# A change to a kernel

A Trainium2 kernel in raw Bass. Each change is traced through the code before it is run; then its result is given, and at the end why.

## The inputs

From the reference program:

~~~python
D_MODEL = 2048
BATCH = 1
SEQ = 256
DEPTH = 1
DEC_BATCH = 8
DEC_SEQ = 4
PAST_LEN = 2048
PAGE_SIZE = 128
D_CONF = D_MODEL
CONF_WIDTH = 31
D_SC = D_MODEL
SC_WIDTH = 3
N_PEER_HEADS = 8
N_KEYS = 128
N_EXPERTS = N_KEYS * N_KEYS
TOPK = 16
D_QUERY = D_MODEL // N_PEER_HEADS
D_SUBKEY = D_QUERY // 2
PEER_BLOCK = 128
ALPHA = (2.0 * DEPTH) ** 0.25
BETA = (8.0 * DEPTH) ** -0.25
LN_EPS = 1e-5
N_IN_COLS = 2 * D_CONF + 3 * D_SC + 2 * D_MODEL
IN_SPLITS = (D_CONF, 2 * D_CONF, 2 * D_CONF + D_SC, 2 * D_CONF + 2 * D_SC,
             2 * D_CONF + 3 * D_SC, 2 * D_CONF + 3 * D_SC + D_MODEL)
kernel_name = 'conformer_shortconv_peer_hybrid_step'
_drawn_inputs = setup_inputs
def setup_inputs(seed: int = 0) -> dict:
    key = jax.random.key(seed)
    ks = jax.random.split(key, 25)
    D = D_MODEL
    L = DEPTH
    def nrm(k, shape, s):
        return jax.random.normal(k, shape, jnp.float32) * s
    return {
        'x_prompt': nrm(ks[0], (BATCH, SEQ, D), 1.0),
        'x_sample': nrm(ks[1], (DEC_BATCH, DEC_SEQ, D), 1.0),
        'state_conv_a': nrm(ks[2], (L, DEC_BATCH, CONF_WIDTH - 1, D_CONF), 0.5),
        'state_conv_b': nrm(ks[3], (L, DEC_BATCH, SC_WIDTH - 1, D_SC), 0.5),
        'c_prompt': nrm(ks[4], (BATCH, D), 1.0),
        'c_sample': nrm(ks[5], (DEC_BATCH, D), 1.0),
        'w_mod': nrm(ks[6], (L, D, 6 * D), 0.1 * D ** -0.5),
        'b_mod': nrm(ks[7], (L, 6 * D), 0.01),
        'w_in': nrm(ks[8], (L, D, N_IN_COLS), D ** -0.5),
        'conv_a_w': nrm(ks[9], (L, CONF_WIDTH, D_CONF), CONF_WIDTH ** -0.5),
        'conv_a_b': nrm(ks[10], (L, D_CONF), 0.01),
        'ln_a_g': 1.0 + nrm(ks[11], (L, D_CONF), 0.02),
        'ln_a_b': nrm(ks[12], (L, D_CONF), 0.02),
        'w_a_out': nrm(ks[13], (L, D_CONF, D), D_CONF ** -0.5),
        'conv_b_w': nrm(ks[14], (L, SC_WIDTH, D_SC), SC_WIDTH ** -0.5),
        'w_b_out': nrm(ks[15], (L, D_SC, D), D_SC ** -0.5),
        'w_o': nrm(ks[16], (L, D, D), BETA * D ** -0.5),
        'ln1_g': 1.0 + nrm(ks[17], (L, D), 0.02),
        'ln1_b': nrm(ks[18], (L, D), 0.02),
        'w_q': nrm(ks[19], (L, D, N_PEER_HEADS * D_QUERY), D ** -0.5),
        'sub_keys': nrm(ks[20], (L, N_PEER_HEADS, 2, N_KEYS, D_SUBKEY), D_SUBKEY ** -0.5),
        'peer_u': nrm(ks[21], (L, N_EXPERTS, D), D ** -0.5),
        'peer_v': nrm(ks[22], (L, N_EXPERTS, D), BETA),
        'ln2_g': 1.0 + nrm(ks[23], (L, D), 0.02),
        'ln2_b': nrm(ks[24], (L, D), 0.02),
    }
def setup_inputs(seed=0):
    import zlib
    import numpy as np
    out = dict(_drawn_inputs(seed))
    spreads = {}
    factors = {'conv_a_b': 3.774, 'ln_a_g': 3.44, 'ln_a_b': 3.709, 'ln2_g': 2.885, 'ln2_b': 2.837}
    for name, (base, spread) in spreads.items():
        noise = np.random.default_rng([zlib.crc32(name.encode()), seed]).standard_normal(out[name].shape)
        drawn = base * np.exp(spread * noise) if base else spread * noise
        out[name] = __import__('jax').numpy.asarray(drawn.astype(out[name].dtype))
    for name, factor in factors.items():
        out[name] = (out[name] * factor).astype(out[name].dtype)
    return out
~~~

## The kernel

This version passes the check below. Parts that the changes do not touch are left out, as marked.

~~~python
from contextlib import ExitStack
import concourse.bass as bass
from concourse import mybir
F32 = mybir.dt.float32
F32R = mybir.dt.float32r
U32 = mybir.dt.uint32
ALU = mybir.AluOpType
ACT = mybir.ActivationFunctionType
AX = mybir.AxisListType
P = 128
D = 2048
NCH = D // P
SEQ, DEC_B, DEC_T = 256, 8, 4
TS = DEC_B * DEC_T
N = SEQ + TS
WA, WB = 31, 3
HA, HB = WA - 1, WB - 1
HEADS, NKEYS, TOPK = 8, 128, 16
ALPHA = 2.0 ** 0.25
EPS = 1e-5
GC = 4
NG = NCH // GC
UNITS = 8
RING = 4
# ... lines 25 to 42 stand in the diff
TILES = [(0, 7), (8, 9), (10, 17)]
STEPS = 18
SAMPLES = 1
ROWS = [P, TS, P]
SCORE_ROUNDS = [(0, 8), (8, 8), (16, 2)]
def at_least(eng, sem, value):
    if isinstance(value, int):
        if value > 0:
            eng.wait_ge(sem, value)
    else:
        eng.wait_ge(sem, value)
def at_least_apart(eng, sem, value):
    at_least(eng, sem, value)
    if not isinstance(value, int):
        eng.nop(nofuse=True)
class Chain:
    def __init__(self, eng, sem):
        self.eng, self.sem, self.n = eng, sem, 0
# ... lines 61 to 72 left out
def hybrid_step(nc, x_prompt, x_sample, state_a, state_b, c_prompt, c_sample, w_mod, b_mod, w_in,
# ... lines 74 to 76 left out
    with ExitStack() as ctx:
        base = 16512
        def at(name, offset, shape, dt=F32):
            return nc.alloc_sbuf_tensor_at(name, shape, dt, offset=base + offset)
        def sem(name):
            return ctx.enter_context(nc.semaphore(name))
        R = NCH * N * 4
        xT = at("xT", 0, [P, NCH, N])
        ybT = at("ybT", R, [P, NCH, N])
# ... lines 86 to 93 left out
        M0 = 178176
# ... lines 95 to 100 left out
        modT = at("modT", M0 + 23040, [P, 6 * NCH, NMC])
        par = at("par", M0 + 26496, [P, NCH, NROW])
        ident = at("ident", M0 + 29952, [P, P])
        ones = at("ones", M0 + 30464, [P, P])
        siluC = at("siluC", 176128, [P, NCH, NM])
        mean = at("mean", M0 + 31552, [P, N])
        rstd = at("rstd", M0 + 32704, [P, N])
        tail = at("tail", M0 + 31552, [P, GC, 96])
# ... lines 109 to 123 stand in the diff
        sampleM = at("sampleM", M0 + 8192, [P, GC, DEC_B, DEC_T])
        keyT = at("keyT", M0, [P, 2 * HEADS, P])
        outA = at("outA", 124928 + 8192, [HA + TS, D])
        outB = at("outB", 159744, [HB + TS, D])
# ... lines 128 to 168 left out
        ps = ctx.enter_context(nc.psum_tensor("ps", [P, 8, 512], F32))
        xScratch = nc.dram_tensor("x_scratch", (P, NCH * N), F32, kind="Internal").ap()
        tailScratch = nc.dram_tensor("tail_scratch", (P, NCH * 96), F32, kind="Internal").ap()
        loaded_par = sem("loaded_par")
        loaded_x = sem("loaded_x")
        loaded_state = sem("loaded_state")
        const_ready = sem("const_ready")
        pool_chain = sem("pool_chain")
# ... lines 177 to 183 stand in the diff
        x_saved = sem("x_saved")
        x_back = sem("x_back")
        rest_in = [sem(f"rest_in{k}") for k in range(MRING)]
        rest_pair = sem("rest_pair")
# ... lines 188 to 194 stand in the diff
        act_hi = sem("act_hi")
        act_lo = sem("act_lo")
        conv_done = sem("conv_done")
# ... lines 198 to 201 left out
        v_chain = sem("v_chain")
        a_chain = sem("a_chain")
        x_scaled = sem("x_scaled")
# ... lines 205 to 222 left out
        scores_out = sem("scores_out")
# ... lines 224 to 243 left out
        w_mod_v = w_mod.rearrange("(k p) n -> p k n", p=P)
# ... lines 245 to 248 left out
        def bank_set(c):
            return 4 * (c % 2) if isinstance(c, int) else (c & 1) * 4
        def group(c, lo=0, hi=N):
            return ps[:, bass.ds(bank_set(c), 4), lo:hi]
        def raw_count(c, u):
# ... lines 254 to 277 stand in the diff
                for u in range(UNITS):
# ... lines 279 to 284 stand in the diff
                for q in range(NQ):
                    in_group(g, q)
            for w, src in enumerate(tails_w):
                def out_group(i):
                    for u in range(UNITS):
                        at_least_apart(sp, lo_ready, UNITS * (C_OUT + NG * w + i) + u - RING + 1)
                        sp.dma_start(raw[:, u % RING], src[:, 2 * u:2 * u + 2, bass.ds(i * 512, 512)])\
                          .then_inc(raw_in[u % RING], 16)
                out_group(0)
                if w == 2:
                    sp.wait_ge(gates_done, 1)
                    sp.dma_start(keyRaw[:, :, :], sub_keys.rearrange("h s n k -> n (h s) k")).then_inc(key_in, 16)
                with sp.Fori(1, NG) as i:
                    out_group(i)
            sp.wait_ge(lo_ready, UNITS * (C_OUT + 4 * NG))
            sp.dma_start(lnG[:, :], ln2_g.broadcast_to((P, D))).then_inc(ln_in, 16)
            sp.dma_start(lnB[:, :], ln2_b.broadcast_to((P, D))).then_inc(ln_in, 16)
            for t in range(3):
                sp.wait_ge(y_ready, t + 1)
                dst = y_sample if t == SAMPLES else y_prompt[t // 2 * P:(t // 2 + 1) * P, :]
                sp.dma_start(dst, fin[0:ROWS[t], :]).then_inc(y_out, 16)
            sp.wait_ge(y_out, 48)
        @block.gpsimd
        def _(pool):
            nc.gpsimd.memset(ident[:, :], 0.0).then_inc(pool_chain, 1)
            pool.wait_ge(pool_chain, 1)
            nc.gpsimd.affine_select(out=ident[:, :], in_=ident[:, :], compare_op=ALU.not_equal, fill=1.0,
# ... lines 312 to 317 stand in the diff
            pool.dma_start(xScratch, xT[:, :, :].rearrange("p a b -> p (a b)")).then_inc(x_saved, 16)
            pool.wait_ge(x_saved, 16)
            def rest_unit(v):
                col = (FIRST + v // UNITS) * 512
                k = 2 * (v % UNITS)
                at_least(pool, rest_pair, (v - MRING) // 2 + 1)
# ... lines 324 to 330 stand in the diff
                               tail[:, :, :].rearrange("p a b -> p (a b)")).then_inc(tail_saved, 16)
            pool.wait_ge(rest_pair, REST * UNITS // 2)
            pool.wait_ge(mod_folded, NMOD)
            pool.dma_start(xT[:, :, :].rearrange("p a b -> p (a b)"), xScratch).then_inc(x_back, 16)
            pool.dma_start(new_a_sample[:, 0:HA - DEC_T, :],
                           state_a.rearrange("(b r) d -> b r d", r=HA)[:, DEC_T:HA, :]).then_inc(state_out, 16)
            pool.wait_ge(tail_saved, 16 * NG)
            pool.wait_ge(psum_free, NIN)
# ... lines 339 to 341 left out
            pool.dma_start(new_a_prompt, outA[0:HA, :]).then_inc(new_out, 16)
            pool.dma_start(new_a_sample[:, HA - DEC_T:HA, :], outA[HA:HA + TS, :]).then_inc(new_out, 16)
            pool.dma_start(new_b_prompt, outB[0:HB, :]).then_inc(new_out, 16)
            for b in range(DEC_B):
                r = HB + DEC_T * b + DEC_T - HB
                pool.dma_start(new_b_sample[b, :, :], outB[r:r + HB, :]).then_inc(new_out, 16)
            pool.wait_ge(new_out, 16 * (3 + DEC_B))
            nc.gpsimd.iota(iota[:, :], pattern=[[1, NCAND]], base=0, channel_multiplier=0).then_inc(const_ready, 1)
# ... lines 350 to 367 left out
            pool.wait_ge(act_lo, 16)
# ... lines 369 to 371 left out
            pool.wait_ge(scores_out, 1 + len(SCORE_ROUNDS))
# ... lines 373 to 376 left out
            pool.wait_ge(idxv_ready, STEPS)
            for k in range(TOPK):
                gather_v(STEPS - 1, 1, k)
# ... lines 380 to 440 stand in the diff
                    out = ps[:, 4 * par_ + n, 0:N]
                    for kk in range(2):
                        kc = 2 * u + kk
                        wh = wH[:, u % RING, kk, n * P:(n + 1) * P]
                        wl = wL[:, u % RING, kk, n * P:(n + 1) * P]
                        nc.tensor.matmul(out, wh, actH[:, kc, :], start=(kc == 0), stop=False,
                                         skip_group_check=True)
                        nc.tensor.matmul(out, wh, actL[:, kc, :], start=False, stop=False,
                                         skip_group_check=True)
# ... lines 450 to 495 stand in the diff
                    for n in range(GC):
                        mm = nc.tensor.matmul(ps[NM * n:NM * (n + 1), bank, 0:N], ones[:, 0:NM],
                                              src[:, GC * g + n, :], start=(g == 0), stop=(g == NG - 1),
                                              skip_group_check=True)
                if NG - 1 in quarters:
                    mm.then_inc(parts_done, 1)
            def fold_sum(n, bank, parts, done):
                pe.wait_ge(parts_out, n)
                nc.tensor.matmul(ps[:, bank, 0:N], ones[:, :], parts[:, :], start=True, stop=True).then_inc(done, 1)
            def product(w, hooks=None):
                def out_group(i, par_):
                    c = C_OUT + NG * w + i
                    pe.wait_ge(psum_free, c - 1)
                    for u in range(UNITS):
                        if u % 2 == 0:
                            pe.wait_ge(act_lo, 4 * (w + 1) + u // 2 + 1)
# ... lines 512 to 521 left out
            def side(jobs, m, bank):
                for c in range(NCH):
                    last = nc.tensor.transpose(ps[0:m, bank + c // GC, (c % GC) * P:(c % GC + 1) * P],
# ... lines 525 to 559 left out
            def score(s, bank):
                at_ = (s % 2) * 2 * NKEYS
                for side_ in range(2):
                    o = at_ + side_ * NKEYS
                    if TILES[SAMPLES][0] <= s <= TILES[SAMPLES][1]:
                        for r in range(4):
                            hs = 2 * (2 * r + s - TILES[SAMPLES][0]) + side_
                            mm = nc.tensor.matmul(ps[32 * r:32 * r + TS, bank, o:o + NKEYS], cyT[:, hs, SEQ:N],
                                                  keyT[:, hs, :], start=True, stop=True)
                    else:
                        t, h = (0, s) if s < HEADS else (1, s - TILES[2][0])
                        hs = 2 * h + side_
                        mm = nc.tensor.matmul(ps[:, bank, o:o + NKEYS], cyT[:, hs, t * P:(t + 1) * P],
# ... lines 573 to 579 left out
            def turn_u2(t):
                for c in range(NCH):
                    src = ybT[:, c, 0:P] if t <= SAMPLES else ybT[:, c, P:2 * P]
                    last = nc.tensor.transpose(ps[:, c // GC, (c % GC) * P:(c % GC + 1) * P], src, ident[:, :])
                last.then_inc(u2_ready, 1)
            turn_u2(0)
            for rnd, (first, count) in enumerate(SCORE_ROUNDS):
                pe.wait_ge(scores_out, rnd + 1)
                for s in range(first, first + count):
                    mm = score(s, 4 + (s - first) // 2)
# ... lines 590 to 601 left out
            def add_experts(s, first):
                for k in range(TOPK):
                    pe.wait_ge(diag_ready, TOPK * s + k + 1)
                    pe.wait_ge(v_in[k % 4], 16 * (4 * s + k // 4 + 1))
                    for n in range(4):
                        mm = nc.tensor.matmul(ps[:, 4 + n, :], diag[:, k, :], vRing[:, k % 4, n * 512:(n + 1) * 512],
                                              start=(first and k == 0), stop=True, skip_group_check=True)
                    mm.then_inc(v_done, 1)
            for t, (a, b) in enumerate(TILES):
                if t == SAMPLES + 1:
                    pe.wait_ge(fs_ready, 1)
                    for n in range(4):
                        mm = nc.tensor.matmul(ps[0:TS, 4 + n, :], fold[:, :], fin[:, n * 512:(n + 1) * 512],
                                              start=True, stop=True)
                    mm.then_inc(folded, 1)
# ... lines 617 to 621 left out
                if t < 2:
                    pe.wait_ge(dot_done, TOPK * (b + 1))
                    if t + 1 == SAMPLES:
                        pe.wait_ge(rep_ready, 3)
                    turn_u2(t + 1)
                add_experts(b, False)
# ... lines 628 to 636 stand in the diff
            def weights(c, u):
# ... lines 638 to 660 stand in the diff
                if ORDER[q] in (A_VAL, H_IN, B_GATE):
# ... lines 662 to 669 stand in the diff
                    out, f = tmp[:, :, :], ACT.Copy
                else:
                    gate = sgA if ORDER[q] == GATE_A else sgB
                    out, f = gate[:, bass.ds(g * GC, GC), :], ACT.Sigmoid
                nc.scalar.activation(out, group(c), f).then_inc(psum_free, 1)
            def keep_conv(g):
                at_least_apart(act, conv_done, g + 1)
                nc.scalar.activation(cyT[:, bass.ds(g * GC, GC), :], acc[:, :, :], ACT.Copy).then_inc(conv_kept, 1)
            def in_groups(g, first):
                for q in range(NQ):
                    c = NQ * g + q
                    for u in range(UNITS):
                        if u == 3:
                            if q > 0:
# ... lines 684 to 690 stand in the diff
                            if not first:
                                at_least_apart(act, tail_saved, 16 * g)
                            at_least_apart(act, psum_free, NQ * g + 4)
# ... lines 694 to 700 left out
                            nc.scalar.activation(
                                tail[:, :, 96 - TS:96].rearrange("p n (b t) -> p n b t", b=DEC_B),
                                cbS[:, :, :, HB:HB + DEC_T], ACT.Copy).then_inc(tail_ready, 1)
# ... lines 704 to 843 left out
            def step(s, par_, first=False):
# ... lines 845 to 849 left out
                for k in range(TOPK):
                    if not first:
                        at_least_apart(act, v_done, TOPK * (s - 1) + k + 1)
                    nc.scalar.activation(diag[:, k, :], ident[:, :], ACT.Copy,
                                         scale=wts[:, par_, k:k + 1]).then_inc(diag_ready, 1)
# ... lines 855 to 870 left out
        def _(dve):
            chain = Chain(dve, v_chain)
            V = nc.vector
            def copy_round(r, outs):
                dve.wait_ge(turned, r + 1)
                for n, (out, src) in enumerate(outs):
                    i = V.tensor_copy(out, src)
                    if n < len(outs) - 1:
# ... lines 879 to 915 stand in the diff
                c0, c1 = sc * NCH, sh * NCH
                part = slice(GC * k, GC * k + GC)
                for c in range(GC * k, GC * k + GC):
                    chain.link(V.tensor_scalar(ybT[:, c, 0:SEQ], src[:, c, 0:SEQ], modT[:, c0 + c, 0:1],
                                               modT[:, c1 + c, 0:1], ALU.mult, ALU.add))
                by = modT[:, c0 + GC * k:c0 + GC * k + GC, 1:NMC].unsqueeze(3).broadcast_to((P, GC, DEC_B, DEC_T))
                off = modT[:, c1 + GC * k:c1 + GC * k + GC, 1:NMC].unsqueeze(3).broadcast_to((P, GC, DEC_B, DEC_T))
                out = tokens4(ybT[:, part, SEQ:N])
                chain.link(V.tensor_tensor(out, tokens4(src[:, part, SEQ:N]), by, ALU.mult))
                chain.all()
                V.tensor_tensor(out, out, off, ALU.add).then_inc(src_ready, 1)
            def split_low_part(n, k, src):
                part = slice(GC * k, GC * k + GC)
                dve.wait_ge(act_hi, 4 * n + k + 1)
                V.tensor_tensor(actL[:, part, :], src[:, part, :], actH[:, part, :].bitcast(F32),
                                ALU.subtract).then_inc(act_lo, 1)
# ... lines 932 to 951 stand in the diff
                at_ = modT[:, m * GC:(m + 1) * GC, :]
                V.tensor_tensor(at_, at_, group(c, FCOL, FCOL + NMC), ALU.add).then_inc(mod_out, 1)
            def weights(c, u):
# ... lines 955 to 968 stand in the diff
                    at_least_apart(dve, psum_free, c + 1)
                    return
                toP, toS, h = (gluP, gluS, HA) if ORDER[q] == A_VAL else (cbP, cbS, HB)
                chain.link(V.tensor_tensor(toP[:, :, h:h + SEQ], group(c, 0, SEQ), tmp[:, :, 0:SEQ], ALU.mult))
# ... lines 973 to 1032 left out
            def in_groups(g, first=False, last=False):
                tap = 0
                for q in range(NQ):
                    c = NQ * g + q
# ... lines 1037 to 1045 stand in the diff
                            if n == LATE - 1:
                                taps_done()
                        if q == 2 and u == 1:
# ... lines 1049 to 1051 left out
                        if (q, u) in (own_units if last else spread) and tap < WA:
                            if tap == 0 and not first:
                                at_least_apart(dve, conv_kept, g)
                            conv_tap(tap)
                            tap += 1
# ... lines 1057 to 1063 stand in the diff
                for u in range(AHEAD):
                    weights(C_OUT + NG * w, u)
            def product(w, evac, hooks=None):
# ... lines 1067 to 1241 left out
            def route(s, par_):
                take_scores(s)
                candidates()
                choose(par_)
            def constants():
                dve.wait_ge(const_ready, 6)
# ... lines 1248 to 1253 left out
            def first_candidates():
                dve.wait_ge(scores_out, 1)
# ... lines 1256 to 1261 left out
            for i in range(NG):
                for u in range(AHEAD if i == 0 else 0, UNITS):
                    weights(C_OUT + 3 * NG + i, u)
                    if (i, u) in hooks:
# ... lines 1266 to 1273 stand in the diff
                    V.scalar_tensor_tensor(out=row, in0=row, scalar=1.0, in1=ps[:, 0:4, :].rearrange("p b n -> p (b n)"),
                                           op0=ALU.mult, op1=ALU.mult,
                                           accum_out=dots[:, par_, k:k + 1]).then_inc(dot_done, 1)
                    if k == 0 and not first:
# ... lines 1278 to 1285 stand in the diff
                chain.link(V.tensor_tensor(ex[:, :], ex[:, :], gel[:, :], ALU.mult))
                chain.all()
                V.tensor_scalar(wts[:, par_, :], ex[:, :], exInv[:, :], None, ALU.mult).then_inc(wts_ready, 1)
                at_least_apart(dve, wts_ready, s + 1)
                at_least_apart(dve, idxv_ready, s + 1)
            def take_sum(t):
                m = ROWS[t]
                dve.wait_ge(v_done, TOPK * (TILES[t][1] + 1))
# ... lines 1294 to 1353 left out
    rows = lambda a: a.reshape(-1, a.shape[-1])
    b_mod = np.asarray(inputs["b_mod"])
# ... lines 1356 to 1378 left out
    for name, shape in outs:
# ... lines 1380 to 1385 left out
~~~

## The check

Each version is built for the chip and then run in the instruction-level simulator with its race detector on. The run must end, and the outputs must be finite and agree with the reference within bounds. A version can fail by a data race, a semaphore race, a deadlock, NaN or inf, wrong values, a read of memory that it has not written, or a refusal by the build. The simulator fills memory that was never written with NaN and refuses most reads of bytes that still belong to an earlier tile. The race detector takes semaphore waits and drains, with what follows from them, as order. Queue order serves between TensorE's matmuls and transposes, except in the row-tile case below; on another engine it does not order a compute instruction's write after an earlier compute instruction's read, whatever the distance. It also counts as data races, when nothing orders them, two engines on one PSUM bank and 32-partition quadrant, reads included; two matmuls from different row tiles of one tiling mode into one bank and quadrant; and two Pool instructions in which different Q7 cores both read or both write the same 16 partitions, the cores being counted from each operand's start partition. A wait on an engine's compute instruction covers its earlier compute instructions. Most reads of SBUF or PSUM bytes last written under another tensor's name are refused, padding included.

## Change 1, to the kernel above

~~~diff
--- before.py
+++ after.py
@@ -25,18 +25,20 @@
 NMOD = 6 * NG
 FIRST = 2 * NG
 REST = NMOD - FIRST
-MQ = 4
+FRING = 6
 MRING = 4
 MCOL, FCOL = 288, 416
 NM = 32
 NQ = 7
+COLS_FIRST = [NG * which + k for k in range(NG) for which in (1, 0)]
+REST_AT = {c: r for r, c in enumerate([2, 3, 4, 5] + [NQ * g + q for g in range(1, NG) for q in range(4)])}
 A_GATE, A_VAL, C_GATE, H_IN, B_GATE, GATE_A, GATE_B = 1, 0, 3, 4, 2, 5, 6
 ORDER = [A_GATE, A_VAL, C_GATE, H_IN, B_GATE, GATE_A, GATE_B]
 NIN = NQ * NG
 SH1, SC1, G1, SH2, SC2, G2 = range(6)
-R_WA, R_WB, R_BA, R_AG, R_AB, R_1G, R_1B, R_MOD, R_C = 0, 31, 34, 35, 36, 37, 38, 39, 45
-NROW = 45 + 1 + DEC_B
 NMC = 1 + DEC_B
+R_C, R_WA, R_WB, R_BA, R_AG, R_AB, R_1G, R_1B, R_MOD = 0, 9, 40, 43, 44, 45, 46, 47, 48
+NROW = NMC + 45
 BLOCKS = [(0, 1, 16), (1, 1, 8), (2, 2, 5), (4, 4, 3), (8, 8, 1)]
 NCAND = sum(r * n for _, r, n in BLOCKS)
 LOWEST = -3.4e38
@@ -109,15 +111,16 @@
         wAg = at("wAg", M0 + 33856, [P, GC, WA])
         wBg = at("wBg", M0 + 34368, [P, GC, WB + 1])
         sel = at("sel", M0 + 34432, [P, NMC])
-        modRing = at("modRing", 5 * R, [P, UNITS, 2, 512])
+        modRing = [at(f"modRing{k}", o, [P, 2, 512])
+                   for k, o in enumerate([4 * R + 4096 * i for i in range(4)] + [M0, M0 + 4096])]
         modZ = at("modZ", M0 + 13824, [P, 2, 512])
         restRing = at("restRing", 0, [P, MRING, 2, 512])
         restZ = [at("restZ0", 173568, [P, GC, P]), at("restZ1", 16384, [P, GC, P])]
         xRaw = at("xRaw", 159744, [P, 2, D])
         parRaw = at("parRaw", 124928, [NROW, D])
         xsRaw = at("xsRaw", 124928 + 8192, [TS, D])
-        stARaw = at("stARaw", R, [4 * HA, 2, D])
-        stBRaw = at("stBRaw", 2 * R, [DEC_B * HB, D])
+        stARaw = at("stARaw", 159744, [4 * HA, 2, D])
+        stBRaw = at("stBRaw", 124928 + 8192, [DEC_B * HB, D])
         tails = at("tails", M0 + 13824, [P, NCH, 96])
         modB = at("modB", M0 + 9216, [P, NCH, NMC])
         keyRaw = at("keyRaw", 124928, [P, 2 * HEADS, P])
@@ -177,7 +180,11 @@
         turned = sem("turned")
         turned_out = sem("turned_out")
         mod_begun = sem("mod_begun")
-        mod_in = [sem(f"mod_in{k}") for k in range(UNITS)]
+        mod_in = [sem(f"mod_in{k}") for k in range(FRING)]
+        loaded_c = sem("loaded_c")
+        c_turned = sem("c_turned")
+        silu_ready = sem("silu_ready")
+        mod_pair = sem("mod_pair")
         mod_copied = sem("mod_copied")
         mod_folded = sem("mod_folded")
         raw_in = [sem(f"raw_in{k}") for k in range(RING)]
@@ -188,7 +195,6 @@
         hi_ready = sem("hi_ready")
         lo_ready = sem("lo_ready")
         mm_unit = sem("mm_unit")
-        mod_unit = sem("mod_unit")
         mod_out = sem("mod_out")
         psum_free = sem("psum_free")
         src_ready = sem("src_ready")
@@ -254,24 +260,19 @@
             return 16 * (2 * c + u // RING + 1)
         @block.sync
         def _(sp):
-            rows = [(conv_a_w, R_WA, WA), (conv_b_w, R_WB, WB), (conv_a_b, R_BA, 1), (ln_a_g, R_AG, 1),
-                    (ln_a_b, R_AB, 1), (ln1_g, R_1G, 1), (ln1_b, R_1B, 1), (b_mod, R_MOD, 6),
-                    (c_prompt, R_C, 1), (c_sample, R_C + 1, DEC_B)]
+            for src, r, n in [(c_prompt, R_C, 1), (c_sample, R_C + 1, DEC_B)]:
+                sp.dma_start(parRaw[r:r + n, :], src).then_inc(loaded_c, 16)
+            sp.dma_start(xRaw[:, :, :], x_prompt.rearrange("(t p) d -> p t d", p=P)).then_inc(loaded_x, 16)
+            sp.dma_start(xsRaw[:, :], x_sample).then_inc(loaded_x, 16)
+            rows = [(b_mod, R_MOD, 6), (conv_a_w[0:16, :], R_WA, 16), (conv_a_w[16:WA, :], R_WA + 16, WA - 16),
+                    (conv_b_w, R_WB, WB), (conv_a_b, R_BA, 1), (ln_a_g, R_AG, 1),
+                    (ln_a_b, R_AB, 1), (ln1_g, R_1G, 1), (ln1_b, R_1B, 1)]
             for src, r, n in rows:
                 sp.dma_start(parRaw[r:r + n, :], src).then_inc(loaded_par, 16)
-            def mod_units(c):
-                for u in range(UNITS):
-                    at_least_apart(sp, mod_unit, UNITS * (c - 1) + u + 1)
-                    sp.dma_start(modRing[:, u], w_mod_v[:, 2 * u:2 * u + 2, bass.ds(c * 512, 512)])\
-                      .then_inc(mod_in[u], 16)
-            sp.dma_start(xRaw[:, :, :], x_prompt.rearrange("(t p) d -> p t d", p=P)).then_inc(loaded_x, 16)
-            sp.dma_start(xsRaw[:, :], x_sample).then_inc(loaded_x, 16)
-            mod_units(0)
-            mod_units(1)
-            sp.dma_start(stARaw[:, :, :], state_a.rearrange("(h q) d -> q h d", h=2)).then_inc(loaded_state, 16)
-            sp.dma_start(stBRaw[:, :], state_b).then_inc(loaded_state, 16)
-            with sp.Fori(2, FIRST) as c:
-                mod_units(c)
+            def load_states():
+                sp.wait_ge(turned, 4)
+                sp.dma_start(stARaw[:, :, :], state_a.rearrange("(h q) d -> q h d", h=2)).then_inc(loaded_state, 16)
+                sp.dma_start(stBRaw[:, :], state_b).then_inc(loaded_state, 16)
             def in_group(g, q):
                 c = NQ * g + q
                 col = ORDER[q] * D + g * 512
@@ -279,6 +280,8 @@
                     at_least_apart(sp, lo_ready, UNITS * c + u - RING + 1)
                     sp.dma_start(raw[:, u % RING], w_in_v[:, 2 * u:2 * u + 2, bass.ds(col, 512)])\
                       .then_inc(raw_in[u % RING], 16)
+                    if isinstance(g, int) and c == 0 and u == RING - 1:
+                        load_states()
             for q in range(NQ):
                 in_group(0, q)
             with sp.Fori(1, NG) as g:
@@ -312,6 +315,15 @@
                                     base=0, pattern=[[-1, P]], channel_multiplier=1).then_inc(const_ready, 1)
             nc.gpsimd.memset(ones[:, :], 1.0).then_inc(const_ready, 1)
             nc.gpsimd.memset(siluC[:, :, NMC:NM], 0.0).then_inc(const_ready, 1)
+            def first_unit(v):
+                col = COLS_FIRST[v // UNITS] * 512
+                k = 2 * (v % UNITS)
+                at_least(pool, mod_pair, (v - FRING) // 2 + 1)
+                pool.dma_start(modRing[v % FRING][:, :, :], w_mod_v[:, k:k + 2, col:col + 512])\
+                    .then_inc(mod_in[v % FRING], 16)
+            for v in range(FIRST * UNITS):
+                first_unit(v)
+            pool.wait_ge(mod_pair, FIRST * UNITS // 2)
             nc.gpsimd.memset(gluP[:, :, 0:HA], 0.0).then_inc(const_ready, 1)
             nc.gpsimd.memset(cbP[:, :, 0:HB], 0.0).then_inc(const_ready, 1)
             pool.wait_ge(x_scaled, 1)
@@ -324,7 +336,7 @@
                 pool.dma_start(restRing[:, v % MRING], w_mod_v[:, k:k + 2, col:col + 512])\
                     .then_inc(rest_in[v % MRING], 16)
             for g in range(NG):
-                for v in range(MQ * UNITS * g, MQ * UNITS * (g + 1)):
+                for v in range(4 * UNITS * g, 4 * UNITS * (g + 1)):
                     rest_unit(v)
                 pool.wait_ge(tail_ready, g + 1)
                 pool.dma_start(tailScratch[:, g * GC * 96:(g + 1) * GC * 96],
@@ -380,61 +392,55 @@
             pool.wait_ge(state_out, 16)
         @block.tensor
         def _(pe):
-            pe.wait_ge(const_ready, 5)
-            n_turned = [0]
-            def turn_round(parts):
-                r = n_turned[0]
-                at_least(pe, turned_out, r - 1)
+            pe.wait_ge(const_ready, 3)
+            pe.wait_ge(loaded_c, 32)
+            for k in range(NCH):
+                last = nc.tensor.transpose(ps[:, 4, 16 * k:16 * k + NMC], parRaw[0:NMC, k * P:(k + 1) * P],
+                                           ident[0:NMC, 0:NMC])
+            last.then_inc(c_turned, 1)
+            def turn_round(r, set_, parts, half=0):
                 for n in range(GC):
                     for src, at_ in parts(n):
-                        k, m = src.shape[0], src.shape[1]
-                        last = nc.tensor.transpose(ps[:, 4 * (r % 2) + n, at_:at_ + k], src, ident[0:k, 0:k])
+                        k = src.shape[0]
+                        last = nc.tensor.transpose(ps[:, set_ + n, half + at_:half + at_ + k], src, ident[0:k, 0:k])
                 last.then_inc(turned, 1)
-                n_turned[0] += 1
             def cols(g, n):
                 return slice((GC * g + n) * P, (GC * g + n + 1) * P)
-            pe.wait_ge(loaded_par, 160)
-            for g in range(NG):
-                turn_round(lambda n: [(parRaw[:, cols(g, n)], 0)])
             pe.wait_ge(loaded_x, 32)
             for g in range(NG):
-                turn_round(lambda n: [(xRaw[:, 0, cols(g, n)], 0), (xRaw[:, 1, cols(g, n)], P),
-                                      (xsRaw[:, cols(g, n)], SEQ)])
-            pe.wait_ge(mod_begun, 10)
-            def mod_group(c, par_):
-                at_least(pe, mod_copied, c - 1)
-                for u in range(UNITS):
-                    pe.wait_ge(mod_in[u], 16 * (c + 1))
-                    for kk in range(2):
-                        kc = 2 * u + kk
-                        q = NM * (kc % 4)
-                        mm = nc.tensor.matmul(ps[q:q + NM, 4 * par_, :], siluC[:, kc, :], modRing[:, u, kk, :],
+                at_least(pe, turned_out, g)
+                turn_round(g, 0, lambda n: [(xRaw[:, 0, cols(g, n)], 0), (xRaw[:, 1, cols(g, n)], P),
+                                            (xsRaw[:, cols(g, n)], SEQ)])
+            pe.wait_ge(loaded_par, 144)
+            for g in range(NG):
+                pe.wait_ge(turned_out, 4 + g)
+                turn_round(4 + g, 0, lambda n: [(parRaw[:, cols(g, n)], 0)])
+            def turn_states(g):
+                turn_round(8 + g, 4, lambda n: [(stARaw[:, 0, cols(g, n)], 0), (stARaw[:, 1, cols(g, n)], 4 * HA),
+                                                (stBRaw[:, cols(g, n)], 8 * HA)], 256 * (g % 2))
+            def mod_group(j):
+                bank = 4 + 2 * (j % 2)
+                if j == 0:
+                    pe.wait_ge(silu_ready, 1)
+                at_least(pe, mod_copied, j - 1)
+                for p in range(UNITS // 2):
+                    for v in (UNITS * j + 2 * p, UNITS * j + 2 * p + 1):
+                        pe.wait_ge(mod_in[v % FRING], 16 * (v // FRING + 1))
+                    for kc in range(4 * p, 4 * p + 4):
+                        at_ = NM * (kc % 4)
+                        mm = nc.tensor.matmul(ps[at_:at_ + NM, bank, :], siluC[:, kc, :],
+                                              modRing[(UNITS * j + kc // 2) % FRING][:, kc % 2, :],
                                               start=(kc < 4), stop=(kc >= NCH - 4), skip_group_check=True)
-                    mm.then_inc(mod_unit, 1)
-            def mod_fold(c, par_):
-                pe.wait_ge(mod_copied, c + 1)
-                at_least(pe, mod_out, c - 1)
+                    mm.then_inc(mod_pair, 1)
+            def mod_fold(j):
+                pe.wait_ge(mod_copied, j + 1)
+                at_least(pe, mod_out, j - 1)
+                if j == 0:
+                    pe.wait_ge(mod_begun, 9)
                 for n in range(GC):
-                    mm = nc.tensor.matmul(ps[:, 4 * par_ + 1, NMC * n:NMC * (n + 1)],
-                                          modZ[:, par_, n * P:(n + 1) * P], sel[:, :], start=True, stop=True)
+                    mm = nc.tensor.matmul(ps[:, 5 + 2 * (j % 2), NMC * n:NMC * (n + 1)],
+                                          modZ[:, j % 2, n * P:(n + 1) * P], sel[:, :], start=True, stop=True)
                 mm.then_inc(mod_folded, 1)
-            pe.wait_ge(turned_out, 8)
-            mod_group(0, 0)
-            mod_group(1, 1)
-            mod_fold(0, 0)
-            mod_fold(1, 1)
-            pe.wait_ge(mod_out, 2)
-            pe.wait_ge(loaded_state, 32)
-            for g in range(NG):
-                turn_round(lambda n: [(stARaw[:, 0, cols(g, n)], 0), (stARaw[:, 1, cols(g, n)], 4 * HA),
-                                      (stBRaw[:, cols(g, n)], 8 * HA)])
-            pe.wait_ge(turned_out, 12)
-            for c in range(2, FIRST):
-                mod_group(c, c % 2)
-                if c > 2:
-                    mod_fold(c - 1, (c - 1) % 2)
-            mod_fold(FIRST - 1, 1)
-            pe.wait_ge(mod_out, FIRST)
             def weight_unit(c, par_, u):
                 pe.wait_ge(lo_ready, UNITS * c + u + 1)
                 for n in range(GC):
@@ -450,46 +456,78 @@
                         mm = nc.tensor.matmul(out, wl, actH[:, kc, :], start=False, stop=(kc == NCH - 1),
                                               skip_group_check=True)
                 mm.then_inc(mm_unit, 1)
-            def rest_units(r, p, set_):
-                m = FIRST + r
-                if p == 0:
-                    pe.wait_ge(mod_copied, m if r % MQ == 0 else m - 1)
+            def same_set(c, of):
+                return max((x for x in of if x < c and x % 2 == c % 2), default=None)
+            def rest_units(c, p):
+                r = REST_AT[c]
+                if p == 0 and (b := same_set(c, REST_AT)) is not None:
+                    pe.wait_ge(mod_copied, FIRST + REST_AT[b] + 1)
                 for v in (UNITS * r + 2 * p, UNITS * r + 2 * p + 1):
                     pe.wait_ge(rest_in[v % MRING], 16 * (v // MRING + 1))
                 for n in range(GC):
                     for kc in range(4 * p, 4 * p + 4):
                         at_ = NM * (kc % 4)
                         slot = (UNITS * r + kc // 2) % MRING
-                        mm = nc.tensor.matmul(ps[at_:at_ + NM, set_ + n, MCOL:MCOL + P], siluC[:, kc, :],
+                        mm = nc.tensor.matmul(ps[at_:at_ + NM, bank_set(c) + n, MCOL:MCOL + P], siluC[:, kc, :],
                                               restRing[:, slot, kc % 2, n * P:(n + 1) * P],
                                               start=False, stop=(kc >= NCH - 4), skip_group_check=True)
                 mm.then_inc(rest_pair, 1)
-            def rest_fold(r, set_):
-                m = FIRST + r
-                pe.wait_ge(mod_copied, m + 1)
-                pe.wait_ge(mod_out, m if r % MQ == 0 else m - 1)
+            def rest_fold(c):
+                r = REST_AT[c - 1]
+                pe.wait_ge(mod_copied, FIRST + r + 1)
+                if (b := same_set(c - 1, REST_AT)) is not None:
+                    pe.wait_ge(mod_out, FIRST + REST_AT[b] + 1)
                 for n in range(GC):
-                    mm = nc.tensor.matmul(ps[:, set_ + n, FCOL:FCOL + NMC], restZ[r % 2][:, n, :], sel[:, :],
+                    mm = nc.tensor.matmul(ps[:, bank_set(c) + n, FCOL:FCOL + NMC], restZ[r % 2][:, n, :], sel[:, :],
                                           start=False, stop=True, skip_group_check=True)
                 mm.then_inc(mod_folded, 1)
-            def in_group(g, q):
-                c = NQ * g + q
+            def in_group(c):
                 at_least(pe, psum_free, c - 1)
-                if 2 <= q < MQ + 2:
-                    pe.wait_ge(mod_copied, FIRST + MQ * g + q - 1)
-                if 3 <= q < MQ + 3:
-                    pe.wait_ge(mod_out, FIRST + MQ * g + q - 2)
+                if c - 2 in REST_AT:
+                    pe.wait_ge(mod_copied, FIRST + REST_AT[c - 2] + 1)
+                if c - 3 in REST_AT:
+                    pe.wait_ge(mod_out, FIRST + REST_AT[c - 3] + 1)
                 for u in range(UNITS):
-                    if c == 0 and u % 2 == 0:
-                        pe.wait_ge(act_lo, u // 2 + 1)
                     weight_unit(c, c % 2, u)
-                    if q < MQ and u % 2 == 0:
-                        rest_units(MQ * g + q, u // 2, bank_set(c))
-                    if 1 <= q <= MQ and u == 5:
-                        rest_fold(MQ * g + q - 1, bank_set(c))
-            for g in range(NG):
-                for q in range(NQ):
-                    in_group(g, q)
+                    if c in REST_AT and u % 2 == 0:
+                        rest_units(c, u // 2)
+                    if c - 1 in REST_AT and u == 5:
+                        rest_fold(c)
+            def early_units(k):
+                pe.wait_ge(act_lo, k + 1)
+                weight_unit(0, 0, 2 * k)
+                weight_unit(0, 0, 2 * k + 1)
+            mod_group(0)
+            mod_group(1)
+            mod_fold(0)
+            mod_group(2)
+            mod_fold(1)
+            mod_group(3)
+            mod_fold(2)
+            pe.wait_ge(turned_out, 8)
+            early_units(0)
+            mod_group(4)
+            mod_fold(3)
+            mod_group(5)
+            mod_fold(4)
+            early_units(1)
+            mod_group(6)
+            mod_fold(5)
+            mod_group(7)
+            mod_fold(6)
+            mod_fold(7)
+            pe.wait_ge(mod_out, FIRST)
+            pe.wait_ge(loaded_state, 32)
+            turn_states(0)
+            turn_states(1)
+            early_units(2)
+            early_units(3)
+            pe.wait_ge(turned_out, 10)
+            turn_states(2)
+            turn_states(3)
+            pe.wait_ge(turned_out, 12)
+            for c in range(1, NIN):
+                in_group(c)
             def channel_sum(src, bank, ready, count, quarters=range(NG)):
                 for g in quarters:
                     pe.wait_ge(ready, count + g + 1)
@@ -628,9 +666,11 @@
         @block.scalar
         def _(act):
             chain = Chain(act, a_chain)
-            act.wait_ge(turned_out, 4)
-            act.wait_ge(const_ready, 5)
-            nc.scalar.activation(siluC[:, :, 0:NMC], par[:, :, R_C:R_C + NMC], ACT.Silu).then_inc(mod_begun, 1)
+            act.wait_ge(const_ready, 3)
+            act.wait_ge(c_turned, 1)
+            nc.scalar.activation(siluC[:, :, 0:NMC],
+                                 ps[:, 4, 0:256].rearrange("p (k r) -> p k r", r=16)[:, :, 0:NMC],
+                                 ACT.Silu).then_inc(silu_ready, 1)
             def split_part(k, src):
                 nc.scalar.activation(actH[:, GC * k:GC * k + GC, :], src[:, GC * k:GC * k + GC, :],
                                      ACT.Copy).then_inc(act_hi, 1)
@@ -638,23 +678,39 @@
                 act.wait_ge(raw_in[u % RING], raw_count(c, u))
                 at_least_apart(act, mm_unit, UNITS * c + u - RING + 1)
                 nc.scalar.activation(wH[:, u % RING], raw[:, u % RING], ACT.Copy).then_inc(hi_ready, 1)
-            def mod_copy(c, par_):
-                at_least(act, mod_folded, c - 1)
-                at_least_apart(act, mod_unit, UNITS * (c + 1))
-                nc.scalar.activation(modZ[:, par_, :], ps[:, 4 * par_, :], ACT.Copy).then_inc(mod_copied, 1)
-            for c in range(FIRST):
-                mod_copy(c, c % 2)
-            for k in range(4):
+            def mod_copy(j):
+                at_least(act, mod_folded, j - 1)
+                act.wait_ge(mod_pair, UNITS // 2 * (j + 1))
+                nc.scalar.activation(modZ[:, j % 2, :], ps[:, 4 + 2 * (j % 2), :], ACT.Copy).then_inc(mod_copied, 1)
+            def early_split(k):
                 act.wait_ge(src_ready, k + 1)
                 split_part(k, ybT)
-            nc.scalar.activation(xT[:, :, :], xT[:, :, :], ACT.Copy, scale=ALPHA).then_inc(x_scaled, 1)
-            act.wait_ge(mod_unit, UNITS * FIRST)
-            def rest_copy(g, q):
-                r = MQ * g + q
+            mod_copy(0)
+            weights(0, 0)
+            weights(0, 1)
+            mod_copy(1)
+            mod_copy(2)
+            mod_copy(3)
+            early_split(0)
+            weights(0, 2)
+            weights(0, 3)
+            mod_copy(4)
+            mod_copy(5)
+            early_split(1)
+            weights(0, 4)
+            weights(0, 5)
+            mod_copy(6)
+            mod_copy(7)
+            early_split(2)
+            weights(0, 6)
+            early_split(3)
+            weights(0, 7)
+            def rest_copy(c):
+                r = REST_AT[c]
                 m = FIRST + r
                 act.wait_ge(mod_copied, m)
                 act.wait_ge(mod_folded, m - 1)
-                nc.scalar.activation(restZ[r % 2][:, :, :], group(NQ * g + q, MCOL, MCOL + P), ACT.Copy)\
+                nc.scalar.activation(restZ[r % 2][:, :, :], group(c, MCOL, MCOL + P), ACT.Copy)\
                     .then_inc(mod_copied, 1)
             def evacuate(g, q):
                 c = NQ * g + q
@@ -662,8 +718,8 @@
                     return
                 act.wait_ge(mm_unit, UNITS * (c + 1))
                 at_least_apart(act, psum_free, c)
-                if q < MQ:
-                    rest_copy(g, q)
+                if c in REST_AT:
+                    rest_copy(c)
                 if ORDER[q] == A_GATE:
                     out, f = tmp[:, :, :], ACT.Sigmoid
                 elif ORDER[q] == C_GATE:
@@ -684,7 +740,10 @@
                                 evacuate(g, q - 1)
                             elif not first:
                                 evacuate(g - 1, NQ - 1)
-                        weights(c, u)
+                        if c > 0:
+                            weights(c, u)
+                        if c == 1 and u == 1:
+                            nc.scalar.activation(xT[:, :, :], xT[:, :, :], ACT.Copy, scale=ALPHA).then_inc(x_scaled, 1)
                         if q == 2 and u == 2 and not first:
                             keep_conv(g - 1)
                         if q == 5 and u == 5:
@@ -879,37 +938,33 @@
                         chain.link(i)
                         chain.all()
                 i.then_inc(turned_out, 1)
-            def bset(r):
-                return slice(4 * (r % 2), 4 * (r % 2) + 4)
             for g in range(NG):
-                copy_round(g, [(par[:, GC * g:GC * g + GC, :], ps[:, bset(g), 0:NROW])])
-            dve.wait_ge(turned_out, 4)
+                copy_round(g, [(xT[:, GC * g:GC * g + GC, :], ps[:, 0:4, 0:N])])
+            for g in range(NG):
+                copy_round(4 + g, [(par[:, GC * g:GC * g + GC, :], ps[:, 0:4, 0:NROW])])
+            dve.wait_ge(turned_out, 8)
             for s in range(6):
                 V.tensor_scalar(modT[:, s * NCH:(s + 1) * NCH, :],
                                 par[:, :, R_MOD + s:R_MOD + s + 1].broadcast_to((P, NCH, NMC)),
                                 1.0 if s in (SC1, G1, SC2, G2) else 0.0, None, ALU.add).then_inc(mod_begun, 1)
             V.tensor_tensor(sel[:, :], ident[:, 0:NMC], ident[:, NM:NM + NMC], ALU.add).then_inc(mod_begun, 1)
             for r in range(2, 4):
-                dve.wait_ge(mod_begun, 6 + r)
+                dve.wait_ge(mod_begun, 5 + r)
                 V.tensor_tensor(sel[:, :], sel[:, :], ident[:, NM * r:NM * r + NMC], ALU.add).then_inc(mod_begun, 1)
-            dve.wait_ge(mod_begun, 10)
-            for g in range(NG):
-                copy_round(4 + g, [(xT[:, GC * g:GC * g + GC, :], ps[:, bset(g), 0:N])])
-            def pre_mod(c, par_):
-                at_least_apart(dve, mod_folded, c + 1)
-                at_ = modT[:, bass.ds(c * GC, GC), :]
-                src = ps[:, 4 * par_ + 1, 0:GC * NMC].rearrange("p (n r) -> p n r", n=GC)
+            dve.wait_ge(mod_begun, 9)
+            def pre_mod(j):
+                dve.wait_ge(mod_folded, j + 1)
+                m = COLS_FIRST[j]
+                at_ = modT[:, m * GC:(m + 1) * GC, :]
+                src = ps[:, 5 + 2 * (j % 2), 0:GC * NMC].rearrange("p (n r) -> p n r", n=GC)
                 V.tensor_tensor(at_, at_, src, ALU.add).then_inc(mod_out, 1)
-            pre_mod(0, 0)
-            pre_mod(1, 1)
             cyA = cyT[:, :, :].rearrange("p (g n) t -> p g (n t)", g=NG)
-            for g in range(NG):
+            def take_states(g):
+                h = 256 * (g % 2)
                 copy_round(8 + g, [
-                    (cyA[:, g, 0:GC * 8 * HA].rearrange("p (n t) -> p n t", n=GC), ps[:, bset(g), 0:8 * HA]),
+                    (cyA[:, g, 0:GC * 8 * HA].rearrange("p (n t) -> p n t", n=GC), ps[:, 4:8, h:h + 8 * HA]),
                     (cyA[:, g, GC * 8 * HA:GC * 8 * (HA + HB)].rearrange("p (n t) -> p n t", n=GC),
-                     ps[:, bset(g), 8 * HA:8 * (HA + HB)])])
-            for c in range(2, FIRST):
-                pre_mod(c, c % 2)
+                     ps[:, 4:8, h + 8 * HA:h + 8 * (HA + HB)])])
             def tokens4(t):
                 return t.rearrange("p c (b t) -> p c b t", b=DEC_B)
             def modulate(k, src, sh, sc):
@@ -932,20 +987,14 @@
             def split_low(n, src):
                 for k in range(4):
                     split_low_part(n, k, src)
-            dve.wait_ge(turned_out, 12)
-            dve.wait_ge(mod_out, 2 * NG)
-            for k in range(4):
-                modulate(k, xT, SH1, SC1)
-                split_low_part(0, k, ybT)
-            def rest_copy(g, q):
-                r = MQ * g + q
+            def rest_copy(c):
+                r = REST_AT[c]
                 m = FIRST + r
                 dve.wait_ge(mod_copied, m)
                 dve.wait_ge(mod_folded, m - 1)
-                V.tensor_copy(restZ[r % 2][:, :, :], group(NQ * g + q, MCOL, MCOL + P)).then_inc(mod_copied, 1)
-            def rest_add(g, q):
-                c = NQ * g + q
-                m = FIRST + MQ * g + q - 1
+                V.tensor_copy(restZ[r % 2][:, :, :], group(c, MCOL, MCOL + P)).then_inc(mod_copied, 1)
+            def rest_add(c):
+                m = FIRST + REST_AT[c - 1]
                 dve.wait_ge(mod_folded, m + 1)
                 dve.wait_ge(mm_unit, UNITS * (c + 1))
                 dve.wait_ge(psum_free, c + 1)
@@ -955,14 +1004,43 @@
                 at_least_apart(dve, hi_ready, UNITS * c + u + 1)
                 V.tensor_tensor(wL[:, u % RING], raw[:, u % RING], wH[:, u % RING].bitcast(F32),
                                 ALU.subtract).then_inc(lo_ready, 1)
+            def early_modulate(k):
+                dve.wait_ge(mod_out, 2 * k + 2)
+                modulate(k, xT, SH1, SC1)
+            weights(0, 0)
+            weights(0, 1)
+            pre_mod(0)
+            pre_mod(1)
+            early_modulate(0)
+            pre_mod(2)
+            split_low_part(0, 0, ybT)
+            weights(0, 2)
+            weights(0, 3)
+            pre_mod(3)
+            early_modulate(1)
+            pre_mod(4)
+            split_low_part(0, 1, ybT)
+            weights(0, 4)
+            weights(0, 5)
+            pre_mod(5)
+            early_modulate(2)
+            pre_mod(6)
+            split_low_part(0, 2, ybT)
+            pre_mod(7)
+            early_modulate(3)
+            weights(0, 6)
+            split_low_part(0, 3, ybT)
+            weights(0, 7)
+            take_states(0)
+            take_states(1)
             def evacuate(g, q):
                 c = NQ * g + q
                 if ORDER[q] not in (A_VAL, H_IN, B_GATE):
                     return
                 at_least_apart(dve, mm_unit, UNITS * (c + 1))
                 at_least_apart(dve, psum_free, c)
-                if q < MQ:
-                    rest_copy(g, q)
+                if c in REST_AT:
+                    rest_copy(c)
                 if ORDER[q] == B_GATE:
                     V.tensor_tensor(ybT[:, bass.ds(g * GC, GC), :], group(c), tmp[:, :, :], ALU.mult)\
                      .then_inc(psum_free, 1)
@@ -1037,9 +1115,14 @@
                     for u in range(UNITS):
                         if u == 3 and q > 0:
                             evacuate(g, q - 1)
-                            if 1 <= q - 1 <= MQ:
-                                rest_add(g, q - 1)
-                        weights(c, u)
+                        if u == 3 and c - 2 in REST_AT:
+                            rest_add(c - 1)
+                        if c > 0:
+                            weights(c, u)
+                        if c == 1 and u == 0:
+                            take_states(2)
+                            take_states(3)
+                            dve.wait_ge(const_ready, 5)
                         if (q, u) in late_units and not first:
                             n = late_units.index((q, u))
                             conv_tap(OWN + n)
@@ -1057,7 +1140,6 @@
                             if tap == WA:
                                 taps_done()
                 chain.restart()
-            dve.wait_ge(x_scaled, 1)
             for g in range(NG):
                 in_groups(g, first=(g == 0), last=(g == NG - 1))
             def weights_ahead(w):
@@ -1266,8 +1348,6 @@
                         hooks[i, u]()
             def step(s, par_, more=True, first=False, pieces=()):
                 chain.restart()
-                if more and not first:
-                    route(s + 1, 1 - par_)
                 for k in range(TOPK):
                     at_least_apart(dve, u_in[k % 4], 16 * (4 * s + k // 4 + 1))
                     row = uRing[k % 4][:, :]
@@ -1278,8 +1358,9 @@
                         V.tensor_copy(idxV[:, par_, :], idxU[:, par_, :]).then_inc(idxv_ready, 1)
                     if k < len(pieces):
                         pieces[k]()
-                    if first and k == TOPK // 2:
-                        dve.wait_ge(scores_out, 2)
+                    if more and k == TOPK // 2:
+                        if first:
+                            dve.wait_ge(scores_out, 2)
                         route(s + 1, 1 - par_)
                 at_least_apart(dve, act_done, 2 * (s + 1))
                 chain.link(V.reciprocal(exInv[:, :], exSum[:, :]))
~~~

### Trace

1. Hunks in order.
 - Constants: `MQ` is removed; `FRING = 6`, `COLS_FIRST` and `REST_AT` are added; the `R_*` rows are renumbered.
 - Buffers: `modRing` becomes six 4096-byte tensors at 4R.. and M0..; `stARaw` moves to 159744 and `stBRaw` to 133120.
 - Semaphores: `mod_unit` is removed; `loaded_c`, `c_turned`, `silu_ready` and `mod_pair` are added.
 - SP: c rows load first, conv_a_w is split in two, the state load moves inside `in_group(0, 0)`, and the mod loads leave SP.
 - Pool: `first_unit` now loads w_mod; the gluP/cbP memsets follow `mod_pair`.
 - PE: a c transpose goes to bank 4, rounds 0 to 7 use banks 0-3, state rounds 8 to 11 use banks 4-7 in halves, mod groups use banks 4 to 7, and group 0 is interleaved as `early_units`.
 - ACT: Silu reads PSUM; copies, splits and weights are interleaved; the xT scaling moves to c = 1.
 - DVE: rounds are reordered, and `early_modulate` and `take_states` are added.
 - `step`: `route(s + 1, ...)` always runs at k = 8.

2. Rows. c takes 0..8, conv_a 9..39, conv_b 40..42, singles 43..47, b_mod 48..53; the sum is 54 = `NROW`, so every parRaw row is written. Nine DMAs give 144 and two give 32, matching `loaded_par, 144` and `loaded_c, 32`.

3. Does the state load overwrite live raw inputs? `stARaw` covers 159744..176128, the bytes of `xRaw`; `stBRaw` starts where `xsRaw` does. `sp.wait_ge(turned, 4)` follows rounds 0 to 3, the only readers of both. siluC begins at 176128, just past the end. restZ0 at 173568 overlaps stARaw, but its first write is `rest_copy(2)`, behind mm_unit 24, which PE reaches after the state transposes.

4. Ring. For v = 6 the Pool waits `mod_pair` ≥ 1, for v = 7 also 1, for v = 63 it waits 29. Pair 0 frees units 0 and 1, and v = 63 reuses unit 57, which lies in pair 28 (the 29th). Each slot has its own `mod_in`, with one DMA in flight. The tenants of 4R and M0 are in lines left out; the Pool memsets of gluP and cbP wait for all 32 pairs.

5. The early mod groups. `mod_group(0)` writes bank 4 after `silu_ready`, so Silu has finished reading. Group 1 is in bank 6; group 2 returns to bank 4 after `mod_copied` ≥ 1. `mod_fold(0)` writes bank 5 after `mod_begun` 9; DVE gives 6 + 1 + 2 = 9. `mod_fold(2)` returns to bank 5 after `mod_out` ≥ 1. `mod_copy(2)` rewrites modZ[0] after `mod_folded` ≥ 1. The four output quadrants are column tiles; K is 128 rows throughout, so no row-tile clash appears.

6. Is the modulation data right? `COLS_FIRST` is [4, 0, 5, 1, 6, 2, 7, 3]. After two pre_mods, blocks 4 (SC1, k=0) and 0 (SH1, k=0) are in modT, and `early_modulate(0)` waits mod_out 2. For k = 3 it waits 8. These agree with the columns read by `modulate`.

7. Can the interleaving stall? PE reaches `early_units(0)` after folds 0 to 2. Its act_lo 1 needs ACT `early_split(0)`, which follows mod_copy(3), whose needs are group 3 and fold 2, both earlier on PE. lo_ready 1 and 2 need ACT weights 0 and 1, earlier. ACT weights(0,4) needs mm_unit 1, from `early_units(0)`. weights(0,7) needs mm_unit 4, from `early_units(1)`. For c = 1, DVE weights(1,0) needs hi_ready 9, whose ACT instruction waits mm_unit 5, from `early_units(2)`. No cycle is visible.

8. The first eight transposition rounds share banks 0-3. Round g waits `turned_out` g, and round 4+g waits 4+g, so PE never writes these banks while DVE copies the previous round. `early_units(0)` is behind turned_out 8. This part is ordered.

9. The state rounds: the same question for banks 4-7. PE runs
 `turn_states(0)`
 `turn_states(1)`
 with nothing between. `turn_states(g)` passes set 4 and half `256 * (g % 2)`, so round 8 writes banks 4,5,6,7 at columns 0..255 and round 9 writes the same four banks at columns 256..511. Columns do not overlap (8·30 + 8·2 = 256), but the banks do.

10. DVE `take_states(0)` calls `copy_round(8, ...)`, which does `dve.wait_ge(turned, r + 1)`, that is turned ≥ 9. Round 8's `last.then_inc(turned, 1)` supplies the ninth increment. DVE then reads `ps[:, 4:8, 0:240]` and `ps[:, 4:8, 240:256]`, while PE may be in round 9 on those banks. All partitions are read, so the quadrants coincide.

11. Could another DVE wait imply that round 9 has ended? The instruction before is `weights(0, 7)`, which needs hi_ready 8; ACT's weights(0,7) needs only mm_unit 4, from `early_units(1)`, before the states. `split_low_part(0, 3)` needs ACT and src_ready, no later PE work. `pre_mod(7)` needs mod_folded 8, also before. Could PE be held instead? Between the two calls `turn_round` has no wait; `pe.wait_ge(turned_out, 10)` comes after `early_units(3)`, past round 9. So nothing orders round 9's writes against round 8's copies. The Trainium skill's PSUM page says two engines on one bank and quadrant collide even at disjoint columns.

12. It recurs: rounds 10 and 11 are also back to back after turned_out 10, and `take_states(2)` starts at turned 11. The old code alternated bank sets by round, which kept a copy and the next round apart.

13. Remaining places. xT scaling on ACT follows src_ready 4, so DVE's modulate has finished reading; Pool waits x_scaled before saving and before restRing reuses xT. `const_ready, 5` on DVE follows the Pool memsets, which depend only on pairs completed earlier. In `step`, the later `route` has consumers in lines left out; at k = 8 it follows the k = 0 idxV copy.

14. Ranking. The one fault found is the bank conflict in steps 9 to 12: PE transposes of round 9 against DVE copies of round 8 in banks 4-7, unordered by any semaphore. It precedes the main input groups and holds for the detector whatever the numbers are; values would likely remain right apart from it. The forecast is a data race.

Verdict before the run: it fails with a data race (chance of passing: 7 in 100).

### Result

The version failed with a data race.

~~~text
PsumBankConflict: PSUM bank conflict (core 0): DVE READ(ps) and the earlier PE WRITE(ps) both use PSUM bank 4, partitions 0-31, and nothing orders them: the earlier instruction is PE instruction #351 and engine DVE is only synchronized with PE instructions through #348.
Prior Instruction I-2767 :  PE Matmult out=[dt.float32@ps_set+2544:[[4096, 128], [1, 16]]] in=[dt.float32@ident_67_set:[[128, 16], [1, 16]], dt.float32@stBRaw_90_set+512:[[2048, 16], [1, 128]]] start_tensor_calc=True stop_tensor_calc=True is_transpose=True tile_size=(32, 128) tile_position=(0, 0) 
Current Instruction I-15865 : DVE TensorCopy wait:S[turned]>=9 out=[dt.float32@cyT_53_set:[[4608, 128], [1, 960]]] in=[dt.float32@ps_set+2048:[[4096, 128], [512, 4], [1, 240]]]  update:S[v_chain]++1
~~~

## Trying a fix

Steps 9 to 12 found it. The PE write at `ps_set+2544` is bank 4, column 496, from `stBRaw` column 512: round 9. The DVE read at `ps_set+2048` behind `turned` >= 9 is round 8's copy. Each pair's copies must wait for its second round: `turned` 10, then 12.

~~~diff
--- before.py
+++ after.py
@@ -961,4 +961,5 @@
             cyA = cyT[:, :, :].rearrange("p (g n) t -> p g (n t)", g=NG)
             def take_states(g):
+                dve.wait_ge(turned, 10 + 2 * (g // 2))
                 h = 256 * (g % 2)
                 copy_round(8 + g, [
~~~

Rounds 8 and 9 now end before either is copied, likewise 10 and 11; `turned_out` 10 and 12 already hold later PE writes back. No cycle appears: PE has no wait inside a pair, and `early_units(3)` needs only `lo_ready` 8 and `act_lo` 4, given before `take_states(0)`. The remaining risk is a second fault behind this early one: buffer tenants in left-out lines, or the moved `route`, whose scratch use is mostly not printed. Chance of passing: 77 in 100.

The patched version passed the check.

The pass confirms that waiting for `turned` 10 and 12 orders each pair's copies after its second round. This cures the fault, though the patched version was not run on a chip. It gives up round 8's copy overlapping round 9's transposes, and round 10's overlapping round 11's. No further place to mend shows in the printed lines. The moved `route` was not tested alone.

## Why change 1 failed

The stated check counts two engines on one PSUM bank and 32-partition quadrant, so disjoint columns do not help. The skill's PSUM page says colliding accesses raise `PSUM_COLLISION` and mostly return wrong data to readers, so on a chip the copy could read wrong data when the two overlap (not run). Before the change, `4 * (r % 2) + n` alternated bank sets, and `at_least(pe, turned_out, r - 1)` held back the reuse of each.

The trace in hindsight. The forecast of a data race was right; steps 9 to 11 decided it. Three statements are false. Step 1: "always runs at k = 8"; the line is `if more and k == TOPK // 2`, so `more` must hold. Step 7: "whose needs are group 3 and fold 2"; `at_least(act, mod_folded, j - 1)` with j = 3 asks for 2, met by `mod_fold(0)` and `mod_fold(1)`. Step 4: "The tenants of 4R and M0 are in lines left out"; `keyT = at("keyT", M0, [P, 2 * HEADS, P])`, which fills the 8192 bytes of the last two ring slots, is printed. None touches the finding. The patched version's pass settles, for the simulator, step 7's doubt about a stall and step 8's ordering, and its wait also covers step 12's rounds 10 and 11. The unprinted lines behind step 4's other tenants and step 13's consumers ran without a fault in that pass.

To carry over. When two PE rounds are packed into column halves of the same PSUM banks and quadrants, check that a wait orders the other engine's copy of one round against the writes of the other round, in either direction, because the conflict goes by bank and quadrant and not by columns.
